# A change to a kernel

A Trainium2 kernel in Tile. Each change is traced through the code before it is run; then its result is given, and at the end why.

## The inputs

From the reference program:

~~~python
D_MODEL = 1024
BATCH = 1
SEQ = 256
DEPTH = 2
GRID_W = 64
CTX_LEN = 256
HEAD_DIM = 64
ATTN_SCALE = HEAD_DIM ** -0.5
CONV_A_CH = D_MODEL // 2
CONV_A_WIDTH = 31
CONV_B_CH = D_MODEL // 2
CONV_B_WIDTH = 3
CONV_SPLITS = [CONV_A_CH, 2 * CONV_A_CH, 2 * CONV_A_CH + CONV_B_CH, 2 * CONV_A_CH + 2 * CONV_B_CH]
CONV_IN_COLS = 2 * CONV_A_CH + 3 * CONV_B_CH
CONV_OUT_ROWS = CONV_A_CH + CONV_B_CH
GQA_Q_HEADS = (D_MODEL // 2) // HEAD_DIM
GQA_KV_HEADS = GQA_Q_HEADS // 4
NA_HEADS = (D_MODEL // 2) // HEAD_DIM
NA_WIN_ROWS = 8
NA_WIN_COLS = 16
Q_BLOCK = 128
ROPE_THETA = 10000.0
ROPE_AXIS_DIM = HEAD_DIM // 2
Q_COLS_C = GQA_Q_HEADS * HEAD_DIM
KV_COLS_C = GQA_KV_HEADS * HEAD_DIM
COLS_D = NA_HEADS * HEAD_DIM
ATTN_SPLITS = [Q_COLS_C, Q_COLS_C + KV_COLS_C, Q_COLS_C + 2 * KV_COLS_C,
               Q_COLS_C + 2 * KV_COLS_C + COLS_D, Q_COLS_C + 2 * KV_COLS_C + 2 * COLS_D]
ATTN_IN_COLS = Q_COLS_C + 2 * KV_COLS_C + 3 * COLS_D
N_GROUPS = 4
DEPTH_2 = 1
def setup_inputs(seed=0):
    out = dict(first_inputs(seed))
    for name, value in second_inputs(seed + 1).items():
        if name != "x":
            out[name + "_2"] = value
    return out
def setup_inputs(seed=0):
    import zlib
    import numpy as np
    out = dict(_drawn_inputs(seed))
    spreads = {}
    factors = {'ctx': 5.836,
     'ada_b': 4.859,
     'conv_a_dw_b': 8.0,
     'conv_a_ln_g': 8.0,
     'conv_a_ln_b': 8.0,
     'q_norm_g': 8.0,
     'k_norm_g': 8.0,
     'na_rel_bias': 8.0,
     'router_b1': 8.0,
     'router_b2': 8.0,
     'b_mod_2': 5.639,
     'norm1_g_2': 6.861,
     'ssm_a_re_2': 64.0,
     'ssm_a_im_2': 64.0,
     'ssm_log_dt_2': 64.0,
     'ssm_b_re_2': 64.0,
     'ssm_b_im_2': 64.0,
     'ssm_c_re_2': 64.0,
     'ssm_c_im_2': 64.0,
     'b_ssm_glu_2': 47.168,
     'kv_norm_g_2': 8.0,
     'idx_k_norm_g_2': 8.0,
     'norm2_g_2': 3.901}
    for name, (base, spread) in spreads.items():
        noise = np.random.default_rng([zlib.crc32(name.encode()), seed]).standard_normal(out[name].shape)
        drawn = base * np.exp(spread * noise) if base else spread * noise
        out[name] = jnp.asarray(drawn.astype(out[name].dtype))
    for name, factor in factors.items():
        out[name] = (out[name] * factor).astype(out[name].dtype)
    return out
~~~

## The kernel

This version passes the check below. Parts that the changes do not touch are left out, as marked.

~~~python
from collections import deque
from contextlib import ExitStack
import numpy as np
import concourse.bass as bass
import concourse.tile as tile
from concourse import mybir
F32 = mybir.dt.float32
F32R = mybir.dt.float32r
I32 = mybir.dt.int32
U32 = mybir.dt.uint32
AF = mybir.ActivationFunctionType
OP = mybir.AluOpType
# ... lines 13 to 15 left out
P = 128
D = 1024
S = 256
NE = 32
# ... lines 20 to 24 left out
EXTRA = (2, 1)
def constants():
    n = np.arange(P)
    parts = {}
# ... lines 29 to 61 left out
class Kernel:
    def __init__(self, ctx, tc, I, out, dbg=None):
# ... lines 64 to 66 left out
        self.cp = ctx.enter_context(tc.tile_pool(name="const", bufs=1))
        self.ring = ctx.enter_context(tc.tile_pool(name="ring", bufs=1))
# ... lines 69 to 72 left out
        self.queue = deque()
        self.deferred = []
        self.bg = []
        self.fillers = deque()
        self.held = None
# ... lines 78 to 80 left out
    def build_stream(self):
        I = self.I
        st = []
        def pk(w, c0, n):
            return w.rearrange("(p k) n -> p k n", p=P)[:, :, c0:c0 + n]
        def kp(w, c0, n):
            return w.rearrange("(k p) n -> p k n", p=P)[:, :, c0:c0 + n]
        def mod(w, sec, halves=(0, 1)):
            for s in sec:
                for h in halves:
                    st.append(("mod", pk(w, s * D + h * 512, 512)))
        ada = [I["ada_w"][0], I["ada_w"][1]]
        wm = I["w_mod_2"][0]
        mod(ada[0], [0, 1])
        cw = I["conv_w_in"][0]
        for s, m in ((1, []), (0, []), (3, [2]), (4, [3]), (2, [4])):
            st.append(("conv", pk(cw, s * 512, 512)))
            mod(ada[0], m)
        st.append(("convo", kp(I["conv_w_out"][0], 0, 512)))
        mod(ada[0], [5], [0])
        st.append(("convo", kp(I["conv_w_out"][0], 512, 512)))
        mod(ada[0], [5], [1])
        mod(ada[1], [0])
        def experts(l):
            for e in range(NE):
                st.append(("gate", I["expert_w_gate"][l][e].rearrange("(p k) n -> p k n", p=P)))
                st.append(("up", I["expert_w_up"][l][e].rearrange("(p k) n -> p k n", p=P)))
                st.append(("down", I["expert_w_down"][l][e].rearrange("(p k) n -> p k n", p=P)))
            for j in range(EXTRA[l]):
                for kind in ("gate", "up", "down"):
                    st.append((kind, (l, j)))
        experts(0)
        mod(ada[1], [1, 2, 3])
        aw = I["attn_w_in"][0]
        for c0, n in ((512, 256), (0, 512), (1280, 512), (1792, 512), (768, 512)):
            st.append(("attn", pk(aw, c0, n)))
        mod(ada[1], [4])
        for h in range(2):
# ... lines 119 to 140 stand in the diff
            st.append(("ffu", pk(I["w_ffn_up_2"][0], j * 512, n)))
            wd = I["w_ffn_down_2"][0]
            st.append(("ffd", wd[j * 512:j * 512 + n, :].rearrange("(k p) n -> p k n", p=P)))
        self.st = st
        self.st_loaded = {}
        self.st_next = 0
        self.st_emit = 0
        self.st_slot = {}
        self.st_free = deque(range(NRING))
        self.st_queue = self.nc.sync
    def st_fill(self):
# ... lines 152 to 159 stand in the diff
                v = self.gather_expert(t, kind, self.ext[l][:, j:j + 1])
            else:
                a, b = ap.shape[1], ap.shape[2]
                v = t[:, 0:a * b].rearrange("p (a b) -> p a b", a=a)
                self.st_queue.dma_start(v, ap)
            self.st_loaded[self.st_emit] = v
            self.st_emit += 1
    def gather_expert(self, t, kind, idx):
        w = self.I["expert_w_" + kind].rearrange("l e (p k) n -> (l e p) (k n)", p=P)
        self.nc.gpsimd.indirect_dma_start(out=t, out_offset=None, in_=w,
                                          in_offset=bass.IndirectOffsetOnAxis(ap=idx, axis=0))
        return t.rearrange("p (k n) -> p k n", k=4 if kind == "down" else 8)
    def w(self, kind):
        i = self.st_next
        assert self.st[i][0] == kind, (self.st[i][0], kind)
        self.st_next += 1
        return self.st_loaded.pop(i), i
    def done(self, *nums):
        self.st_free.extend(self.st_slot.pop(i) for i in nums)
        self.st_fill()
    def push(self, pre, pe):
        self.queue.append((pe, pre() if pre else None))
        while len(self.queue) > LEAD:
            self.pop()
    def pop(self):
        pe, got = self.queue.popleft()
        pe(got)
        self.step()
    def step(self):
# ... lines 189 to 192 left out
        self.tick()
    def after(self, n, f):
        self.deferred.append((n, f))
    def flush(self):
        while self.queue:
            self.pop()
        while self.deferred:
            self.step()
    def tick(self):
        for g in list(self.bg):
            if next(g, self) is self:
                self.bg.remove(g)
    def slowly(self, g, first, n):
        for _ in range(first):
            yield
        for _ in g:
            for _ in range(n):
                yield
    def drain_bg(self):
        while self.bg:
            self.tick()
# ... lines 214 to 220 left out
    def parts(self, hi, lo, x):
        self.act(hi, x, AF.Copy)
        self.tt(lo, x, hi.bitcast(F32), OP.subtract)
    def features(self, w, c0, n, xh, xl, T, post, bank=None):
        nk = w.shape[1]
        def pe(HL):
            H, L = HL
            for b in range((n + P - 1) // P):
                m = min(P, n - b * P)
                cs = slice(b * P, b * P + m)
                a = (bank or self.acc)()
                for k in range(nk):
                    self.mm(a[0:m, 0:T], H[:, k, cs], xh[:, k, 0:T], k == 0, False)
                    self.mm(a[0:m, 0:T], H[:, k, cs], xl[:, k, 0:T], False, False)
                    self.mm(a[0:m, 0:T], L[:, k, cs], xh[:, k, 0:T], False, k == nk - 1)
                post(c0 // P + b, a)
        self.push(lambda: self.split(w[:, :, c0:c0 + n]), pe)
    def tokens(self, w, num, xh, xl, tiles, post, accs=None, first=True, last=True):
        nk, n = w.shape[1], w.shape[2]
        st = accs if accs is not None else {}
        def pe(HL, k):
            H, L = HL
            for t in tiles:
                if t not in st or (accs is None and k == 0):
                    st[t] = self.acc()
                ts = slice(t * P, (t + 1) * P)
                for j in range(2):
                    s, e = first and k + j == 0, last and k + j == nk - 1
                    self.mm(st[t][:, 0:n], xh[:, k + j, ts], H[:, j], s, False)
                    self.mm(st[t][:, 0:n], xl[:, k + j, ts], H[:, j], False, False)
                    self.mm(st[t][:, 0:n], xh[:, k + j, ts], L[:, j], False, e)
                if last and k == nk - 2:
                    post(t, st[t])
            if k == nk - 2 and num is not None:
                self.done(num)
        for k in range(0, nk, 2):
            self.push(lambda k=k: self.split(w[:, k:k + 2]), lambda HL, k=k: pe(HL, k))
# ... lines 258 to 278 left out
    def act(self, out, in_, f, **kw):
        self.nc.scalar.activation(out, in_, f, **kw)
    def tt(self, out, a, b, op):
        self.nc.vector.tensor_tensor(out=out, in0=a, in1=b, op=op)
    def ts(self, out, a, s1, op0, s2=None, op1=None):
        if op1 is None:
            self.nc.vector.tensor_scalar(out=out, in0=a, scalar1=s1, scalar2=None, op0=op0)
        else:
            self.nc.vector.tensor_scalar(out=out, in0=a, scalar1=s1, scalar2=s2, op0=op0, op1=op1)
    def stt(self, out, a, s, b, op0, op1):
        self.nc.vector.scalar_tensor_tensor(out=out, in0=a, scalar=s, in1=b, op0=op0, op1=op1)
# ... lines 290 to 304 left out
    def setup(self):
        nc, I, cp = self.nc, self.I, self.cp
# ... lines 307 to 323 left out
        self.modc = cp.tile([P, 3, 6, 8, 2], F32, name="modc")
        rows = cp.tile([80, P], F32, name="rows")
# ... lines 326 to 336 left out
        self.rows = rows[0:o]
    def setup2(self):
        nc, I, cp = self.nc, self.I, self.cp
        nc.gpsimd.dma_start(self.modb[:, 2], I["b_mod_2"][0].rearrange("(s p k) -> p s k", s=6, p=P))
        self.lncol = cp.tile([P, 4, 2, 8], F32, name="lncol")
        for i, n in enumerate(("ln1_g", "ln1_b", "ln2_g", "ln2_b")):
            nc.gpsimd.dma_start(self.lncol[:, i], I[n].rearrange("l (p k) -> p l k", p=P))
        self.gcol = cp.tile([P, 2, 8], F32, name="gcol")
        nc.gpsimd.dma_start(self.gcol[:, 0], I["norm1_g_2"][0].rearrange("(p k) -> p k", p=P))
        nc.gpsimd.dma_start(self.gcol[:, 1], I["norm2_g_2"][0].rearrange("(p k) -> p k", p=P))
        self.rowt = cp.tile([P, 80], F32, name="rowt")
        self.rb = cp.tile([36, 2], F32, name="rb")
        nc.gpsimd.dma_start(self.rb[0:4], I["router_b1"].rearrange("l n -> n l"))
        nc.gpsimd.dma_start(self.rb[4:36], I["router_b2"].rearrange("l n -> n l"))
        def turn():
            pt = self.pt()
            o = self.rows.shape[0]
            self.tr(pt[:, 0:o], self.rows)
            nc.vector.tensor_copy(self.rowt[:, 0:o], pt[:, 0:o])
        return turn
    def rcol(self, name, i):
        o, n = self.roff[name]
        return self.rowt[:, o + i:o + i + 1]
    def modsec(self, m, s, nsplit=0):
        M = 2 if m == 2 else 4
        cc = self.cc2 if m == 2 else self.cc4
        box = {}
        def job(h, k):
            w, num = box["w"] if k else box.setdefault("w", self.w("mod"))
            sp = k // 2 >= 4 - nsplit
            return (lambda: self.split(w[:, k:k + 2])) if sp else None, lambda HL: pe(HL, w, num, h, k)
        def pe(HL, w, num, h, k):
            if k == 0:
                box["a"] = self.pd() if not self.held or len(self.held) < 2 else self.acc()
            a = box["a"][0:M]
            for j in range(2):
                c = cc[:, k + j]
                if HL:
                    self.mm(a, c, HL[0][:, j], k + j == 0, False)
                    self.mm(a, c, HL[1][:, j], False, k + j == 7)
                else:
# ... lines 378 to 389 stand in the diff
                yield job(h, k)
    def mods(self, m, sec, nsplit=0):
        for s in sec:
            for p in self.modsec(m, s, nsplit):
                self.push(*p)
# ... lines 395 to 403 stand in the diff
            while self.fillers:
                p = next(self.fillers[0], None)
                if p:
                    p[1](None)
                    self.step()
                    break
                self.fillers.popleft()
    def modcol(self, row, M, m, s, hs):
        pt = self.pt()
        for k in range(8):
            v = row[0:M].rearrange("m (p k) -> m k p", k=8)[:, k]
            if hs.start:
                self.mm(pt[hs, k * M:(k + 1) * M], v, self.c("ident")[0:M, 0:M], True, True)
            else:
                self.tr(pt[hs, k * M:(k + 1) * M], v)
        n = M // 2
        v = pt[hs, 0:8 * M].rearrange("p (k i) -> p k i", i=M)
        o = self.modc[hs, m, s, :, 0:n]
        for i in range(n):
            self.tt(o[:, :, i], v[:, :, i], self.modb[hs, m, s], OP.add)
# ... lines 424 to 426 left out
    def put(self, col):
        v = self.small.tile([P, 8], F32, tag="rowcol", bufs=5, name="rowcol")
        self.nc.vector.tensor_copy(v, col)
# ... lines 430 to 432 left out
    def get(self, pool, d, tag, bufs=1):
        t = pool.tile([P, D], F32, tag=tag, bufs=bufs, name=tag)
        self.nc.gpsimd.dma_start(t, d.partition_broadcast(P))
        return t
    def row(self, pool, col, tag, bufs=1):
        return self.get(pool, self.put(col), tag, bufs)
    def bcast_half(self, out, col):
        pd = self.pd()
        for k in range(4):
            self.mm(pd[:, k * P:(k + 1) * P], col[:, k:k + 1].to_broadcast([P, P]), self.c("ident"), True, True)
# ... lines 443 to 449 left out
        st = pool.tile([P, 2, 6], F32, tag="bn", bufs=2, name="bn")
# ... lines 451 to 457 left out
    def fold(self, pool, l, i, m, s_sc, s_sh, n, tag):
        G = pool.tile([P, 2, 2, 8], F32, tag=tag, bufs=1, name=tag)
# ... lines 460 to 465 left out
    def transposed(self, x, T, k, nk=8):
        pt = self.pt()
        for t in range(T):
            self.tr(pt[:, t * P:(t + 1) * P], x[:, t].rearrange("t (p k) -> t k p", k=nk)[:, k])
        return pt
# ... lines 471 to 478 left out
    def prepare(self, pool, x, T, G, xh, xl):
        v = {}
        for k in range(10):
            if k < 8:
                v[k] = pool.tile([P, T * P], F32, tag="v", bufs=3, name="v")
                self.affine(v[k], self.transposed(x, T, k), G, k, T)
            if 1 <= k < 9:
                self.act(xh[:, k - 1], v[k - 1], AF.Copy)
            if k > 1:
                self.tt(xl[:, k - 2], v.pop(k - 2), xh[:, k - 2].bitcast(F32), OP.subtract)
    def conv(self):
        nc, I, tc = self.nc, self.I, self.tc
        with ExitStack() as es:
# ... lines 492 to 495 left out
            xh = pool.tile([P, 8, 512], F32R, name="xh")
            xl = pool.tile([P, 8, 512], F32R, name="xl")
            ya = pool.tile([P, 4, 512], F32, name="ya")
            tmp = pool.tile([P, 4, 2, S], F32, name="tmp")
            es2 = ExitStack()
# ... lines 501 to 511 left out
            G = pool.tile([P, 2, 2, 8], F32, name="G")
# ... lines 513 to 516 left out
            def section(f):
                w, num = self.w("conv")
                def post(c, a):
                    f(c, a.rearrange("p (s t) -> p s t", s=2))
                    if c == 3:
                        self.done(num)
# ... lines 523 to 560 left out
            mods = (p for s in (2, 3, 4) for p in self.modsec(0, s))
# ... lines 562 to 569 left out
            self.drain_bg()
            es2.close()
            mix = es.enter_context(tc.tile_pool(name="mix", bufs=1))
            g1 = [self.row(mix, self.modc[:, 0, 2, :, i], f"g1{i}") for i in range(2)]
            w, num = self.w("convo")
# ... lines 575 to 593 left out
            for c in range(4):
                self.tt(ya[:, c], ya[:, c], rs, OP.mult)
                self.act(ya[:, c], ya[:, c], AF.Silu, scale=self.rcol("conv_a_ln_g", c),
                         bias=self.rcol("conv_a_ln_b", c))
# ... lines 598 to 602 left out
            post = self.mixed(mix, x, 4, 0, g1)
            self.tokens(w[:, 0:4], num, xh, xl, range(4), post(0), accs, False, True)
            w, num = self.w("convo")
# ... lines 606 to 611 left out
    def mixed(self, pool, x, T, l, g1):
        st = pool.tile([P, T, 2, 6], F32, name="bn")
        mv = pool.tile([P, T, 2], F32, name="mv")
        def half(h):
            def post(t, a):
                cs = slice(h * 512, (h + 1) * 512)
                u = pool.tile([P, 512], F32, tag="mo", bufs=2, name="mo")
                self.tt(u, a, g1[t // 2][:, cs], OP.mult)
                if l == 0:
                    self.stt(x[:, t, cs], x[:, t, cs], ALPHA, u, OP.mult, OP.add)
                else:
                    self.tt(x[:, t, cs], x[:, t, cs], u, OP.add)
                self.nc.vector.bn_stats(st[:, t, h], x[:, t, cs])
                if h == 1:
                    self.nc.vector.bn_aggr(mv[:, t], st[:, t])
                    if t == T - 1:
                        self.normed(pool, mv, T, lambda t: x[:, t])
# ... lines 629 to 641 left out
    def mixer_out(self, yh, yl, x, T, l, kind):
        with self.tc.tile_pool(name="mix", bufs=1) as pool:
            g1 = [self.row(pool, self.modc[:, l, 2, :, i], f"g1{i}") for i in range(T // 2)]
            self.folded(l)
            post = self.mixed(pool, x, T, l, g1)
            for h in range(2):
                w, num = self.w(kind)
                self.tokens(w, num, yh, yl, range(T), post(h))
            self.flush()
    def moe(self, l, T):
# ... lines 652 to 654 left out
        if l:
            rows = [self.put(self.lncol[:, 2 + i, l]) for i in range(2)]
        rt = {"wk": self.small.tile([P, 2, T], F32, tag=f"wk{l}", name="wk"),
              "ik": self.small.tile([P, 2, T], I32, tag=f"ik{l}", name="ik")}
        es_rw = ExitStack()
        rp = es_rw.enter_context(tc.tile_pool(name="rw", bufs=1, side="right"))
# ... lines 661 to 663 left out
        with ExitStack() as es:
            mp = es.enter_context(tc.tile_pool(name="moe", bufs=1))
# ... lines 666 to 671 left out
            self.ext[l] = mp.tile([P, 2], I32, name="rows")
            with tc.tile_pool(name="route", bufs=1) as rp:
                self.route(rp, l, T, x, hhl, rt)
            es_rw.close()
            with ExitStack() as es2:
                ep = es2.enter_context(tc.tile_pool(name="exp", bufs=1))
                self.experts(ep, l, T, Y, hhl, rt)
            with ExitStack() as es2:
                ep = es2.enter_context(tc.tile_pool(name="over", bufs=1))
                rv = nc.values_load(rt["nb"][0:1, 0:1], min_val=0, max_val=2 * T,
                                    skip_runtime_bounds_check_because="a count of blocks")
                with tc.If(rv > 0):
                    self.overflow(ep, l, T, rv, hhl, rt)
# ... lines 685 to 708 stand in the diff
                for h in range(2):
                    nc.vector.bn_stats(st[:, t, h], y0[:, h * 512:(h + 1) * 512])
                nc.vector.bn_aggr(mv[:, t], st[:, t])
            self.normed(cp, mv, T, lambda t: ys[t][0])
            if l:
# ... lines 714 to 720 stand in the diff
        i8 = pool.tile([P, 8], U32, tag="pki", name="pki")
        oh = pool.tile([P, NE], F32, tag="pko", name="pko")
        d = pool.tile([P, NE], F32, tag="pkd", name="pkd")
        base = pool.tile([P, 1], F32, tag="pkb", name="pkb")
        tm = pool.tile([P, T, NE], F32, tag="pkt", name="pkt")
# ... lines 726 to 733 left out
        self.stt(rest, oh, -float(SLOTS), rest, OP.mult, OP.add)
# ... lines 735 to 739 left out
        nc.vector.tensor_copy(rows, d[:, 0:1])
        return oh, base
    def route(self, rp, l, T, x, hhl, rt):
# ... lines 743 to 746 left out
        G = self.hG
        hT = rp.tile([P, 8, NT], F32, name="hT")
        for k in range(8):
            self.affine(hT[:, k], self.transposed(x, T, k), G, k, T)
# ... lines 751 to 754 left out
        self.act(LT, a[0:36, 0:NT], AF.Identity, bias=self.rb[:, l:l + 1])
# ... lines 756 to 766 left out
        for _ in range(2):
            self.tt(*los.pop(0), OP.subtract)
        pt = self.pt()
# ... lines 770 to 787 left out
        gi = rp.tile([P, T], F32, name="gi")
# ... lines 789 to 806 left out
        A = rp.tile([P, T, NE], F32, name="A")
# ... lines 808 to 844 left out
        self.g2rows = [self.put(self.modc[:, l, 5, :, i]) for i in range(n)]
    def blocks(self, ep, l, T, rt):
        nc = self.nc
        pr, fi = rt["pr"], rt["fi"]
        self.ts(rt["rest"], rt["cnt"], -float(SLOTS), OP.add)
        keep = ep.tile([P, 2, T], F32, name="keep")
        row = ep.tile([P, 2, T], F32, name="row")
        self.ts(keep, pr, float(SLOTS), OP.is_lt)
        self.stt(row, fi, float(SLOTS), pr, OP.mult, OP.add)
        self.tt(row, row, keep, OP.mult)
        for j in range(EXTRA[l]):
            yield
            e = ep.tile([P, 1], F32, name="e")
            _, base = self.pick(ep, l, T, rt, e, self.ext[l][:, j:j + 1], rt["px"][:, :, j])
            yield
            u = ep.tile([P, 2, T], F32, tag="u", name="u")
            v = ep.tile([P, 2, T], F32, tag="v", name="v")
            self.ts(u, pr, base, OP.subtract)
            self.ts(v, u, 0.0, OP.is_ge)
            self.stt(v, u, float(SLOTS), v, OP.is_lt, OP.mult)
            self.stt(v, fi, e, v, OP.is_equal, OP.mult)
            self.tt(keep, keep, v, OP.add)
            self.stt(u, u, float((NE + j) * SLOTS), v, OP.add, OP.mult)
            self.tt(row, row, u, OP.add)
        nbt = ep.tile([P, NE], F32, name="nbt")
        nbf = ep.tile([P, 2 * T], F32, name="nbf")
        for j in range(2 * T):
            self.ts(nbt, rt["rest"], float(j * SLOTS), OP.is_gt)
            nc.vector.tensor_reduce(out=nbf[:, j:j + 1], in_=nbt, axis=AX.X, op=OP.add)
            if j % 2:
                yield
        nc.vector.tensor_reduce(out=nbt[:, 0:1], in_=nbf, axis=AX.X, op=OP.add)
        nc.vector.tensor_copy(rt["nb"], nbt[:, 0:1])
        self.tt(rt["wk"], rt["wts"], keep, OP.mult)
        nc.vector.tensor_copy(rt["ik"], row)
# ... lines 880 to 899 left out
    def experts(self, ep, l, T, Y, hhl, rt):
# ... lines 901 to 907 left out
        NB = NE + EXTRA[l]
# ... lines 909 to 938 left out
            return [ep.tile([P, 2, 8, P], F32R, tag="xs", bufs=3, name="xs") for _ in range(2)]
        st = {}
# ... lines 941 to 955 left out
        def down(e, wd):
            hs, ls = halves(e)
# ... lines 958 to 969 left out
            w, num = wd
            jobs = []
            for h in range(2):
                cs = slice(h * 512, (h + 1) * 512)
                def end(a, h=h, cs=cs):
                    self.act(lod[hs], a[ls], AF.Copy)
                    self.tt(ysb[hs, cs], a[hs], lod[hs], OP.add)
                    if h == 1:
                        self.done(num)
                        if e % 2:
                            nc.sync.dma_start(Y[(e - 1) * SLOTS:(e + 1) * SLOTS, :], ysb)
                        elif e == NB - 1:
                            nc.sync.dma_start(Y[e * SLOTS:(e + 1) * SLOTS, :], ysb[0:SLOTS])
                jobs += gemm(f"d{h}", lambda: box["hT"], w, 4, cs, self.nsd, end)
# ... lines 984 to 988 left out
        self.push(None, lambda _: [dispatch(cur, OH, k, 4) for k in (4, 5)])
        now = cur
        self.bg += [self.slowly(self.blocks(ep, l, T, rt), 30, 1), self.slowly(self.residual(ep, l, T), 14, 1)]
        if l:
            self.bg.append(self.slowly(self.ssm_tables(), 40, 5))
        full = slice(0, 512)
        behind = None
        for e in range(NB + 1):
            q, j = divmod(e, 4)
            turn, rest = behind or (None, [])
            if e == NB:
                self.push(*turn)
                for p in rest:
                    self.push(*p)
                self.drain_bg()
                break
            hs, ls = halves(e)
            if j == 0:
                now = cur
            xs = now[j // 2][:, j % 2]
            def end_g(a, hs=hs, ls=ls):
                self.act(lo[hs], a[ls], AF.Copy)
                self.tt(g[hs], a[hs], lo[hs], OP.add)
                self.act(sg[hs], g[hs], AF.Silu)
                self.done(ng)
# ... lines 1014 to 1023 stand in the diff
                if e == 0 and i == 0:
                    self.push(None, lambda _, c=cur, o=OH: [dispatch(c, o, k, 4) for k in (6, 7)])
                if i == 1 and turn:
                    self.push(*turn)
            if j == 0 and q + 1 < nq:
                self.push(None, lambda _, q=q: st.update(OH=onehot(q + 1)))
            for p in rest:
                self.push(*p)
            if j >= 2 and q + 1 < nq:
                if j == 2:
                    cur = new_xs()
                n = min(4, NB - 4 * (q + 1))
                for k in range(4 * (j - 2), 4 * (j - 1)):
                    self.push(None, lambda _, k=k, c=cur, n=n: dispatch(c, st["OH"], k, n))
            for p in gemm("u", lambda xs=xs: xs, w, 8, full, self.nsu, end_u):
                self.push(*p)
            behind = down(e, self.w("down"))
        self.flush()
    def overflow(self, ep, l, T, rv, hhl, rt):
        nc, tc, x = self.nc, self.tc, self.x
        hs, ls = slice(0, 64), slice(64, 128)
# ... lines 1045 to 1051 left out
        rows = ep.tile([P, 1], I32, name="rows")
# ... lines 1053 to 1056 left out
        xs = ep.tile([P, 8, P], F32R, name="xs")
# ... lines 1058 to 1061 left out
        def prod(lhs, w, n, cs):
# ... lines 1063 to 1065 left out
            self.act(lo, a[ls], AF.Copy)
            return a
        with tc.For_i(0, rv, 1):
            oh, _ = self.pick(ep, l, T, rt, e, rows, px)
# ... lines 1070 to 1109 left out
    def attn(self):
        nc, I, tc = self.nc, self.I, self.tc
        x = self.x
        with ExitStack() as es:
# ... lines 1114 to 1122 left out
            with tc.tile_pool(name="attni", bufs=1) as ip:
# ... lines 1124 to 1127 left out
            with tc.tile_pool(name="attnr", bufs=1) as hp:
# ... lines 1129 to 1135 left out
            with tc.tile_pool(name="attnh", bufs=1) as hp:
# ... lines 1137 to 1140 left out
    def attn_in(self, pool, x, qT, kT, vc, qdT, kdT, vd):
# ... lines 1142 to 1144 left out
        xh = pool.tile([P, 8, 512], F32R, name="xh")
        xl = pool.tile([P, 8, 512], F32R, name="xl")
        G = self.fold(pool, 0, 2, 1, 1, 0, 2, "G")
# ... lines 1148 to 1196 left out
        w, num = self.w("attn")
        self.tokens(w, num, xh, xl, range(4), post_kv)
        w, num = self.w("attn")
        self.tokens(w, num, xh, xl, range(2), post_q)
        for T, dst in ((512, kdT), (None, None), (S, qdT)):
            w, num = self.w("attn")
# ... lines 1203 to 1205 left out
            def post(c, a, T=T, dst=dst, num=num):
                self.copy(dst[:, c], a[:, 0:T])
                if c == 3:
                    self.done(num)
# ... lines 1210 to 1212 left out
    def heads(self, hp, x, qT, kT, vc, qdT, kdT, vd, oh, ol):
        nc, I = self.nc, self.I
        rb = I["na_rel_bias"]
        bias = hp.tile([P, 8, 2, 4, 64], F32, name="bias")
# ... lines 1217 to 1227 left out
        def head(h, na):
# ... lines 1229 to 1239 left out
            def scores():
# ... lines 1241 to 1243 left out
                for t in range(2):
                    s = self.acc()
                    self.mm(s, q[:, t * P:(t + 1) * P], k, True, not na)
                    if na:
                        self.mm(s[:, 0:S], self.c("flip8"), bias[:, h, t].rearrange("p r c -> p (r c)"), False, True)
                    nc.vector.tensor_reduce(out=m[:, t:t + 1], in_=s, axis=AX.X, op=OP.max)
                    ss.append(s)
                self.ts(m, m, -0.125, OP.mult)
                for t in range(2):
                    p = hp.tile([P, 512], F32, tag="p", bufs=4, name="p")
                    nc.scalar.activation(p, ss[t], AF.Exp, scale=0.125, bias=m[:, t:t + 1],
                                         accum_out=su[:, t:t + 1])
                    ps.append(p)
# ... lines 1257 to 1267 left out
            def values():
# ... lines 1269 to 1271 left out
                self.parts(oh[rs, c], ol[rs, c], pv[rs, 0:S])
# ... lines 1273 to 1275 left out
        for i in range(n + 2):
            if i < n:
                todo[i][0]()
            if 1 <= i < n + 1:
                todo[i - 1][1]()
# ... lines 1281 to 1288 stand in the diff
            self.nc.scalar.activation(hn[:, t], h[:, t], AF.Square, accum_out=ss[:, t:t + 1])
# ... lines 1290 to 1300 stand in the diff
        with ExitStack() as es:
            pool = es.enter_context(tc.tile_pool(name="sec", bufs=1))
            self.dump("x4", h[:, 0:2])
            ath = pool.tile([P, 4, S], F32R, name="ath")
            atl = pool.tile([P, 4, S], F32R, name="atl")
            yh = pool.tile([P, 4, S], F32R, name="yh")
            yl = pool.tile([P, 4, S], F32R, name="yl")
            with ExitStack() as es2:
                q1 = es2.enter_context(tc.tile_pool(name="sec1", bufs=1))
                uh = q1.tile([P, 8, S], F32R, name="uh")
# ... lines 1311 to 1364 stand in the diff
            accs = {}
            for t in range(2):
                for hh in range(2):
                    accs[t, hh] = self.acc()
            ss = pool.tile([P, 2], F32, name="ssf")
            def finish(t, hh, a):
                cs = slice(hh * 512, (hh + 1) * 512)
                u = pool.tile([P, 512], F32, tag="mo", bufs=2, name="mo")
                self.tt(u, a, g2[:, cs], OP.mult)
                self.tt(h[:, t, cs], h[:, t, cs], u, OP.add)
            for j in range(6):
                n = 4 if j < 5 else 2
                (wg, ng), (wu, nu), (wd, nd) = self.w("ffg"), self.w("ffu"), self.w("ffd")
                hv = pool.tile([P, 4, S], F32, tag="hv", bufs=2, name="hv")
                hh_ = pool.tile([P, 4, S], F32R, tag="hh", bufs=2, name="hh")
                hl_ = pool.tile([P, 4, S], F32R, tag="hl", bufs=2, name="hl")
                def post_g(c, a, hv=hv, n=n, ng=ng):
                    self.act(hv[:, c], a[:, 0:S], AF.Silu)
                    if c == n - 1:
                        self.done(ng)
                def post_u(c, a, hv=hv, n=n, nu=nu, hh_=hh_, hl_=hl_):
                    self.tt(hv[:, c], a[:, 0:S], hv[:, c], OP.mult)
                    self.parts(hh_[:, c], hl_[:, c], hv[:, c])
                    if c == n - 1:
                        self.done(nu)
                for c in range(n):
                    self.features(wg, c * P, P, uh, ul, S, post_g, self.pd)
                for c in range(n):
                    self.features(wu, c * P, P, uh, ul, S, post_u, self.pd)
                for hh in range(2):
                    cs = slice(hh * 512, (hh + 1) * 512)
                    last = j == 5
                    def post(t, a, hh=hh, last=last):
                        if last:
                            finish(t, hh, a)
                    self.tokens(wd[:, :, cs], nd if hh else None, hh_, hl_, range(2), post,
                                {t: accs[t, hh] for t in range(2)}, j == 0, last)
            self.flush()
# ... lines 1403 to 1410 left out
    def ssm_tables(self):
# ... lines 1412 to 1428 left out
        oa, _ = self.roff["ssm_a_re_2"]
        ob, _ = self.roff["ssm_a_im_2"]
# ... lines 1431 to 1458 left out
        c0, s0 = pw[:, 0, 0], pw[:, 1, 0]
# ... lines 1460 to 1484 left out
        for i, (x1, x2, op) in enumerate(((bre, bim, OP.subtract), (bim, bre, OP.add))):
            self.tt(t1, x1, cr_b, OP.mult)
            self.tt(t2, x2, ci_b, OP.mult)
            for u in range(2):
                hs = slice(u * 64, (u + 1) * 64)
# ... lines 1490 to 1506 left out
        for k in range(1, 8):
            c0, s0 = pw[:, 0, k - 1], pw[:, 1, k - 1]
# ... lines 1509 to 1539 left out
    def ssm(self, mp, space, xsT, yh, yl):
# ... lines 1541 to 1564 left out
        for it, (half, jj) in enumerate(order):
# ... lines 1566 to 1610 left out
            if jj == 3:
                yield
                for cc in range(2):
                    c = 2 * half + cc
                    self.stt(y[:, cc], xsT[:, c], self.rcol("ssm_d_2", c), y[:, cc], OP.mult, OP.add)
                self.act(y, y, AF.Gelu_apprx_tanh)
                self.parts(yh[:, cs], yl[:, cs], y)
    def middle(self, mp, uh, ul, yh, yl, ath, atl):
# ... lines 1619 to 1628 left out
        xsT = mp.tile([P, 4, S], F32, name="xsT")
        qiT = mp.tile([P, 2, S], F32, name="qiT")
        ckT = mp.tile([P, S], F32, name="ckT")
        kiT = mp.tile([P, S], F32, name="kiT")
        ckv = mp.tile([P, 2, P], F32, name="ckv")
        ki2 = mp.tile([P, 2, 2, 64], F32, name="ki2")
        wi = mp.tile([P, 2, 4], F32, name="wi")
# ... lines 1636 to 1651 stand in the diff
            nc.scalar.activation(sq, a[:, 0:P], AF.Square, accum_out=ss[:, 0:1])
            nc.scalar.activation(sq[:, 0:64], a[:, 384:448], AF.Square, accum_out=ss[:, 1:2])
            r = self.rsqrt(mp, ss[:, 0:1], 1, 1.0 / P, 1e-6, "ra")
            self.stt(ckv[:, t], a[:, 0:P], r, kvg, OP.mult, OP.mult)
            r = self.rsqrt(mp, ss[:, 1:2], 1, 1.0 / 64, 1e-6, "rb")
            for u in range(2):
                self.stt(ki2[:, t, u], a[:, 384:448], r, kig, OP.mult, OP.mult)
# ... lines 1659 to 1665 left out
            self.after(2, turn)
        w2, n2 = self.w("in2")
        for c in range(2):
            self.features(w2, P + c * P, P, uh, ul, S, lambda j, a: self.copy(qiT[:, j - 1], a[:, 0:S]))
        self.tokens(w2, n2, uh, ul, range(2), post_kv)
        w3, n3 = self.w("in2")
        def post_q(c, a):
            self.copy(qT[:, c], a[:, 0:S])
            if c == 3:
                self.done(n3)
# ... lines 1676 to 1687 stand in the diff
        for i in range(2):
            a = self.acc()
            for j in range(2):
                k = 2 * i + j
                self.mm(a[:, j * S:(j + 1) * S], uk[:, k * P:(k + 1) * P], ckT, True, True)
# ... lines 1693 to 1699 left out
        for t, (cs, nk) in enumerate(spans):
            sc = mp.tile([P, S], F32, tag="sc", bufs=2, name="sc")[:, 0:nk]
            for u in range(2):
# ... lines 1703 to 1709 left out
                for g in range(2):
                    h = 2 * g + u
                    self.stt(sc, rl[:, g], wi[:, t, h:h + 1], sc if u + g else cz[:, cs], OP.mult, OP.add)
# ... lines 1713 to 1719 left out
            self.stt(mask[:, cs], mask[:, cs], -BIG, cz[:, cs], OP.mult, OP.add)
# ... lines 1721 to 1762 left out
    def run(self):
        nc, I, tc = self.nc, self.I, self.tc
        self.ext = {}
        self.small = self.ctx.enter_context(tc.tile_pool(name="small", bufs=1))
# ... lines 1767 to 1775 left out
        self.sp = self.es_ssm.enter_context(tc.tile_pool(name="ssm", bufs=1, side="right"))
# ... lines 1777 to 1805 left out
~~~

## The check

Each version is built for the chip and then run in the instruction-level simulator with its race detector on. The run must end, and the outputs must be finite and agree with the reference within bounds. A version can fail by a data race, a semaphore race, a deadlock, NaN or inf, wrong values, a read of memory that it has not written, or a refusal by the build. The simulator fills memory that was never written with NaN and refuses most reads of bytes that still belong to an earlier tile. Tile gives a tile its slot at its first write; tiles of one tag take their slots in the order in which the code first writes them, while other ready work may be reordered; a deadlock over slots is found when the kernel is built. The race detector takes semaphore waits and drains, with what follows from them, as order. Queue order serves between TensorE's matmuls and transposes, except in the row-tile case below; on another engine it does not order a compute instruction's write after an earlier compute instruction's read, whatever the distance. It also counts as data races, when nothing orders them, two engines on one PSUM bank and 32-partition quadrant, reads included; two matmuls from different row tiles of one tiling mode into one bank and quadrant; and two Pool instructions in which different Q7 cores both read or both write the same 16 partitions, the cores being counted from each operand's start partition. A wait on an engine's compute instruction covers its earlier compute instructions. Most reads of SBUF or PSUM bytes last written under another tensor's name are refused, padding included.

## Change 1, to the kernel above

~~~diff
--- before.py
+++ after.py
@@ -119,22 +119,26 @@
             st.append(("attno", kp(I["attn_w_out"][0], h * 512, 512)))
         mod(ada[1], [5])
         experts(1)
-        mod(wm, [0, 1, 2])
+        mod(wm, [0, 1])
         w2 = I["w_in_2"][0]
         st.append(("in2", pk(w2, 0, 512)))
-        st += [("space", None), ("space", None)]
+        st += [("space", F32)] * 3
         for c0, n in ((1024, 452), (512, 512)):
             st.append(("in2", pk(w2, c0, n)))
-        mod(wm, [3, 4, 5])
+        for s, c0 in ((2, 1476), (3, 2500)):
+            for h in range(2):
+                mod(wm, [s], [h])
+                st.append(("in2", pk(w2, c0 + h * 512, 512)))
+        mod(wm, [4])
         wg = I["w_ssm_glu_2"][0]
+        for c0 in (1024, 1536, 0, 512):
+            st.append(("glu", kp(wg, c0, 512)))
+        st.append(("space", F32R))
         for h in range(2):
-            st.append(("in2", pk(w2, 1476 + h * 512, 512)))
-            st.append(("in2", pk(w2, 2500 + h * 512, 512)))
-            st.append(("glu", kp(wg, 1024 + h * 512, 512)))
-            st.append(("glu", kp(wg, h * 512, 512)))
             st.append(("proj", kp(I["w_attn_proj_2"][0], h * 512, 512)))
         for h in range(2):
             st.append(("out2", kp(I["w_out_2"][0], h * 512, 512)))
+        mod(wm, [5])
         for j in range(6):
             n = 512 if j < 5 else 256
             st.append(("ffg", pk(I["w_ffn_gate_2"][0], j * 512, n)))
@@ -152,8 +156,8 @@
         while self.st_emit < len(self.st) and self.st_free and self.st_queue:
             kind, ap = self.st[self.st_emit]
             slot = self.st_slot[self.st_emit] = self.st_free.popleft()
-            t = self.ring.tile([P, 4096], F32, tag=f"w{slot}", name="w")
-            if ap is None:
+            t = self.ring.tile([P, 4096], ap if kind == "space" else F32, tag=f"w{slot}", name="w")
+            if kind == "space":
                 v = t
             elif isinstance(ap, tuple):
                 l, j = ap
@@ -378,12 +382,12 @@
                     self.mm(a, c.bitcast(F32), w[:, k + j], k + j == 0, k + j == 7)
             if k == 6:
                 self.done(num)
-                def end(now):
-                    row = self.small.tile([4, 512], F32, tag="modrow", bufs=1, name="modrow")
+                def end(pool=None):
+                    row = (pool or self.small).tile([4, 512], F32, tag="modrow", bufs=2 if pool else 1, name="modrow")
                     self.act(row[0:M], a, AF.Copy)
                     col = lambda: self.modcol(row, M, m, s, slice(64 * h, 64 * h + 64))
-                    col() if now else self.after(2, col)
-                self.held.append(end) if self.held is not None else end(False)
+                    col() if pool else self.after(2, col)
+                self.held.append(end) if self.held is not None else end()
         for h in range(2):
             box.pop("w", None)
             for k in range(0, 8, 2):
@@ -395,9 +399,9 @@
     def hold(self, n):
         self.held = []
         self.fill(n)
-    def release(self):
+    def release(self, pool):
         for end in self.held:
-            end(True)
+            end(pool)
         self.held = None
     def fill(self, n):
         for _ in range(n):
@@ -685,24 +689,26 @@
         with ExitStack() as es:
             cp = es.enter_context(tc.tile_pool(name="comb", bufs=1))
             ys = [[cp.tile([P, D], F32, tag=f"y{i}", bufs=T, name="y") for i in range(2)] for t in range(T)]
-            if l:
-                rows = [self.get(cp, rows[i], f"row{i}") for i in range(2)]
             for t in range(T):
                 for i in range(2):
                     nc.gpsimd.indirect_dma_start(
                         out=ys[t][i], out_offset=None, in_=Y,
                         in_offset=bass.IndirectOffsetOnAxis(ap=rt["ik"][:, i, t:t + 1], axis=0))
-            g2 = [self.get(cp, self.g2rows[i], f"g2{i}") for i in range(T // 2)]
-            if l == 0:
-                self.fillers.extend(self.modsec(1, s) for s in (1, 2, 3, 4, 5))
-            else:
-                self.fillers.extend(self.modsec(2, s) for s in range(6))
-            self.hold(24)
+                if t == 0:
+                    g2 = [self.get(cp, self.g2rows[i], f"g2{i}") for i in range(T // 2)]
+            if l:
+                rows = [self.get(cp, rows[i], f"row{i}") for i in range(2)]
+            self.fillers.extend(self.modsec(1 + l, s) for s in range(1 - l, 6))
             st = cp.tile([P, T, 2, 6], F32, name="bn")
             mv = cp.tile([P, T, 2], F32, name="mv")
             for t in range(T):
                 y0, y1 = ys[t]
                 self.act(y0, y0, AF.Copy, scale=rt["wk"][:, 0, t:t + 1])
+                if t == 0:
+                    self.st_queue = nc.scalar
+                    self.st_fill()
+                    self.st_queue = nc.sync
+                    self.hold(24 - 8 * l)
                 self.stt(y0, y1, rt["wk"][:, 1, t:t + 1], y0, OP.mult, OP.add)
                 self.tt(y0, y0, g2[t // 2], OP.mult)
                 self.tt(y0, y0, x[:, t], OP.add)
@@ -714,7 +720,8 @@
                 for i, op in enumerate((OP.mult, OP.add)):
                     for t in range(T):
                         self.tt(x[:, t], x[:, t], rows[i], op)
-            self.release()
+            else:
+                self.release(cp)
     def pick(self, pool, l, T, rt, e, rows, px):
         nc = self.nc
         m8 = pool.tile([P, 8], F32, tag="pk8", name="pk8")
@@ -1014,10 +1021,12 @@
             w, ng = self.w("gate")
             jobs = gemm("g", lambda xs=xs: xs, w, 8, full, self.nsg, end_g)
             w, nu = self.w("up")
-            def end_u(a, hs=hs, ls=ls, nu=nu):
+            def end_u(a, hs=hs, ls=ls, nu=nu, e=e):
                 self.act(lo[hs], a[ls], AF.Copy)
                 self.tt(g[hs], a[hs], lo[hs], OP.add)
                 self.tt(g[hs], g[hs], sg[hs], OP.mult)
+                if e == NB - 1:
+                    self.st_queue = None
                 self.done(nu)
             for i, p in enumerate(jobs):
                 self.push(*p)
@@ -1281,8 +1290,6 @@
             if 2 <= i:
                 todo[i - 2][2]()
     def rms_mod(self, pool, h, uh, ul, gi, s_sc, s_sh):
-        A = pool.tile([P, 8], F32, tag="rmA", name="rmA")
-        self.tt(A, self.gcol[:, gi], self.modc[:, 2, s_sc, :, 0], OP.mult)
         hn = pool.tile([P, 2, D], F32, tag="hn", name="hn")
         ss = pool.tile([P, 2], F32, tag="ss2", name="ss2")
         for t in range(2):
@@ -1290,11 +1297,12 @@
         r = self.rsqrt(pool, ss, 2, 1.0 / D, 1e-6, "rm")
         for t in range(2):
             self.ts(hn[:, t], h[:, t], r[:, t:t + 1], OP.mult)
-        for k in range(8):
-            v = pool.tile([P, S], F32, tag="rmv", bufs=2, name="rmv")
-            pt = self.transposed(hn, 2, k)
-            self.ts(v, pt[:, 0:S], A[:, k:k + 1], OP.mult, self.modc[:, 2, s_sh, k, 0:1], OP.add)
-            self.parts(uh[:, k], ul[:, k], v)
+        if self.held:
+            self.release(pool)
+        G = pool.tile([P, 2, 1, 8], F32, tag="rmG", name="rmG")
+        self.tt(G[:, 0, 0], self.gcol[:, gi], self.modc[:, 2, s_sc, :, 0], OP.mult)
+        self.nc.vector.tensor_copy(G[:, 1, 0], self.modc[:, 2, s_sh, :, 0])
+        self.prepare(pool, hn, 2, G, uh, ul)
     def second(self):
         nc, I, tc = self.nc, self.I, self.tc
         h = self.x
@@ -1311,54 +1319,54 @@
                 ul = q1.tile([P, 8, S], F32R, name="ul")
                 with tc.tile_pool(name="rm", bufs=1) as rp:
                     self.rms_mod(rp, h, uh, ul, 0, 1, 0)
-                with tc.tile_pool(name="mid", bufs=1) as mp:
-                    self.middle(mp, uh, ul, yh, yl, ath, atl)
+                mp = es2.enter_context(tc.tile_pool(name="mid", bufs=1))
+                ga, gb, nums = self.middle(mp, uh, ul, yh, yl, ath, atl)
                 self.es_ssm.close()
                 gp = es2.enter_context(tc.tile_pool(name="glu", bufs=1))
-                mh = gp.tile([P, 8, S], F32R, name="mh")
-                ml = gp.tile([P, 8, S], F32R, name="ml")
-                ga = gp.tile([P, 4, S], F32, name="ga")
-                gb = gp.tile([P, 4, S], F32, name="gb")
-                gg = gp.tile([P, 4, S], F32, name="gg")
                 g1 = self.row(gp, self.modc[:, 2, 2, :, 0], "g1")
-                for hh in range(2):
-                    def post_a(j, a):
-                        self.act(ga[:, j], a[:, 0:S], AF.Sigmoid)
-                    def post_b(j, a):
-                        self.act(gb[:, j], a[:, 0:S], AF.Sigmoid)
-                    def post_g(j, a, hh=hh):
-                        self.act(gg[:, j], a[:, 0:S], AF.Sigmoid, bias=self.rcol("b_ssm_glu_2", 8 + 4 * hh + j))
-                        self.tt(ga[:, j], ga[:, j], gg[:, j], OP.mult)
-                    def post_v(j, a, hh=hh):
-                        self.stt(ga[:, j], a[:, 0:S], self.rcol("b_ssm_glu_2", 4 * hh + j), ga[:, j], OP.add, OP.mult)
-                    def post_p(j, a, hh=hh):
-                        self.tt(gb[:, j], a[:, 0:S], gb[:, j], OP.mult)
-                        self.tt(ga[:, j], ga[:, j], gb[:, j], OP.add)
-                        self.parts(mh[:, 4 * hh + j], ml[:, 4 * hh + j], ga[:, j])
-                    for kind, n, xs, f in (("in2", P, (uh, ul), post_a), ("in2", P, (uh, ul), post_b),
-                                           ("glu", S, (yh, yl), post_g), ("glu", S, (yh, yl), post_v),
-                                           ("proj", S, (ath, atl), post_p)):
+                def blocks(kind, xh, xl, n, f):
+                    for hh in range(2):
                         w, num = self.w(kind)
-                        def post(j, a, f=f, num=num):
-                            f(j, a)
+                        def post(j, a, hh=hh, num=num):
+                            f(4 * hh + j, a[:, 0:S])
                             if j == 3:
                                 self.done(num)
                         for c0 in range(0, 512, n):
-                            self.features(w, c0, n, xs[0], xs[1], S, post)
+                            self.features(w, c0, n, xh, xl, S, post)
+                def post_g(j, a):
+                    gg = gp.tile([P, S], F32, tag="gg", bufs=2, name="gg")
+                    self.act(gg, a, AF.Sigmoid, bias=self.rcol("b_ssm_glu_2", 8 + j))
+                    self.tt(ga[:, j], ga[:, j], gg, OP.mult)
+                def post_v(j, a):
+                    self.stt(ga[:, j], a, self.rcol("b_ssm_glu_2", j), ga[:, j], OP.add, OP.mult)
+                def post_p(j, a):
+                    self.tt(gb[:, j], a, gb[:, j], OP.mult)
+                    self.tt(ga[:, j], ga[:, j], gb[:, j], OP.add)
+                    self.parts(mh[:, j], ml[:, j], ga[:, j])
+                blocks("glu", yh, yl, S, post_g)
+                blocks("glu", yh, yl, S, post_v)
+                while self.queue:
+                    self.pop()
+                self.drain_bg()
+                space, n5 = self.w("space")
+                mh, ml = (space[:, i * 2048:(i + 1) * 2048].rearrange("p (j t) -> p j t", j=8) for i in range(2))
+                blocks("proj", ath, atl, S, post_p)
                 for hh in range(2):
-                    w, num = self.w("out2")
+                    w, n = self.w("out2")
                     def post(t, a, hh=hh):
                         cs = slice(hh * 512, (hh + 1) * 512)
                         u = gp.tile([P, 512], F32, tag="mo", bufs=2, name="mo")
                         self.tt(u, a, g1[:, cs], OP.mult)
                         self.tt(h[:, t, cs], h[:, t, cs], u, OP.add)
-                    self.tokens(w, num, mh, ml, range(2), post)
+                    self.tokens(w, n, mh, ml, range(2), post)
                 self.flush()
+                self.done(*nums, n5)
         self.dump("h1", h[:, 0:2])
         with ExitStack() as es:
             pool = es.enter_context(tc.tile_pool(name="ffn", bufs=1))
             uh = pool.tile([P, 8, S], F32R, name="uh")
             ul = pool.tile([P, 8, S], F32R, name="ul")
+            self.hold(8)
             self.rms_mod(pool, h, uh, ul, 1, 4, 3)
             g2 = self.row(pool, self.modc[:, 2, 5, :, 0], "g2")
             fg = self.load_bcast(pool, I["final_g_2"], "fg")
@@ -1636,16 +1644,19 @@
         sq = mp.tile([P, P], F32, name="sq")
         ss = mp.tile([P, 2], F32, name="ss")
         w, num = self.w("in2")
-        (space1, num1), (space2, num2) = self.w("space"), self.w("space")
+        (space1, num1), (space2, num2), (space3, num3) = (self.w("space") for _ in range(3))
+        ga, gb = (space3[:, i * 2048:(i + 1) * 2048].rearrange("p (j t) -> p j t", j=8) for i in range(2))
         qT, kT, V = (space2[:, i * 1024:(i + 1) * 1024] for i in range(3))
         qT, kT = (v.rearrange("p (j t) -> p j t", j=4) for v in (qT, kT))
         V = V.rearrange("p (t d) -> p t d", t=2)
         mask = space2[:, 3072:3072 + 3 * P]
+        scan = []
         def post_xs(c, a):
             self.copy(xsT[:, c], a[:, 0:S])
             if c == 3:
                 self.done(num)
-                self.bg.append(self.ssm(mp, space1, xsT, yh, yl))
+                scan.append(self.ssm(mp, space1, xsT, yh, yl))
+                self.bg += scan
         for c in range(4):
             self.features(w, c * P, P, uh, ul, S, post_xs)
         def post_kv(t, a):
@@ -1676,12 +1687,25 @@
                 self.bg.append(self.dsa(mp, cz, uk, uv, qiT, ckT, kiT, wi, qT, kT, V, mask, ath, atl))
         for c in range(4):
             self.features(w3, c * P, P, uh, ul, S, post_q)
+        mods = (p for q in (2, 3) for p in self.modsec(2, q))
+        for dst in (ga, gb):
+            for hh in range(2):
+                for _ in range(4):
+                    self.push(*next(mods))
+                w4, n4 = self.w("in2")
+                def post(j, a, dst=dst, hh=hh, n4=n4):
+                    self.act(dst[:, 4 * hh + j], a[:, 0:S], AF.Sigmoid)
+                    if j == 3:
+                        self.done(n4)
+                for c in range(4):
+                    self.features(w4, c * P, P, uh, ul, S, post)
+        self.mods(2, [4])
         while self.queue:
             self.pop()
-        self.fill(24)
-        self.flush()
-        self.drain_bg()
-        self.done(num1, num2)
+        while scan[0] in self.bg:
+            self.tick()
+        self.done(num1)
+        return ga, gb, (num2, num3)
     def dsa(self, mp, cz, uk, uv, qiT, ckT, kiT, wi, qT, kT, V, mask, ath, atl):
         nc = self.nc
         spans = [(slice(0, P), P), (slice(P, 3 * P), S)]
~~~

### Trace

1. The hunks in order.
- `build_stream`: reorders the second model's entries, with three F32 spaces, one F32R space, and the w_mod_2 sections split as [0,1], [2], [3], [4], [5].
- `st_fill`: a space takes its dtype from the entry.
- `modsec.end`: takes a pool, and tag `modrow` has bufs 2 there.
- `release(pool)`: passes the pool to each end.
- `moe` combine: a new fillers range, `hold(24 - 8 * l)`, a refill on the scalar queue, and release only for l = 0.
- `end_u`: sets `st_queue = None` at the last block.
- `rms_mod`: releases held ends, builds `G` [P,2,1,8], and calls `prepare`.
- `second`: pool `mid` stays open, mh/ml live in a space slot, `blocks` replaces the loops, and `hold(8)` comes before the ffn norm.
- `middle`: ga/gb sit in space3, sections 2, 3 and 4 come through `modsec`/`mods`, `fill(24)` goes, and only the scan is drained.

2. Stream entries against consumers. Each section has two halves, so it takes 2 "mod" entries and yields 2 × 4 = 8 jobs. The wm entries are 4+2+2+2+2 = 12. The consumers are `hold(16)` with 4, the `mods` generator for q in (2, 3) with 4, `self.mods(2, [4])` with 2, and `hold(8)` with 2. That is 12, so no unseen line can take another without breaking the kind assert in `w`.

3. Order of kinds. After [0,1] come in2, space ×3, in2 and in2, and `middle` takes w, three spaces, w2 and w3. Then four times 2 jobs' weights are wanted against 1 entry per half. `mod(wm, [s], [h])` is one entry, and `for _ in range(4): self.push(*next(mods))` is one half, which calls `w("mod")` once at k = 0. Then comes one in2. The two sides match. Next are mod [4] ×2, glu ×4, space, proj ×2, out2 ×2 and mod [5] ×2, which the code follows in that order. `blocks("glu", ..., post_g)` takes 1024 and 1536, and post_v takes 0 and 512, each matching its bias columns.

4. Loader pause. At e = NB-1, `end_u` clears `st_queue`, so `done` only frees slots. The down of that block is two entries after its gate and is normally already loaded; NRING's value is left out. In `moe`, `self.st_queue = nc.scalar` with `self.st_fill()` comes before `hold`, so the mod weights exist before `w("mod")`.

5. Held ends. For l = 1, 16 jobs leave 4 ends. The first two banks come from `pd()` and the rest from `acc()`. In `rms_mod` each end copies its bank into a `modrow` slot and transposes it at once, so two slots rotate without a cycle. `if self.held` holds, and `release` sets `held = None`. Later `modsec` calls therefore take the `after(2, col)` path.

6. `G` and `prepare`. T = 2 gives v [P,256], and G[:,0,0] and G[:,1,0] are both written just before. The body of `affine` is left out. xh/xl [P,8,256] fit the loops for k = 0, 1..8 and 9. Sections 0 and 1 are in modc by then, since release precedes the multiply.

7. F32R space. mh and ml are written by `parts` through `act` and `tensor_tensor` as F32R, for j = 0..7, before `tokens` reads them. Nothing unwritten is read there. The slots of ga/gb and space2 are freed only at `self.done(*nums, n5)` after `flush`. `drain_bg()` comes before the proj reads ath/atl. Pool `mid` is open throughout. The order holds. The totals of `mid` plus `glu` cannot be formed from the printed lines.

8. Which section does each filler job write? The deque for l = 1 gets `self.modsec(1 + l, s) for s in range(1 - l, 6)`, that is, six generators with m = 2 and s = 0,1,2,3,4,5. Each s is bound when `modsec` is called. `hold(16)` runs 8 jobs of s = 0; the next `next` gives None and a `popleft`; then 8 jobs of s = 1 run. Left over are the exhausted s = 1 and the untouched s = 2, 3, 4, 5.

9. `middle` no longer calls `fill`. It builds fresh generators, `self.modsec(2, q)` for 2 and 3, and `self.mods(2, [4])`. Neither touches the deque. In the earlier version, `hold(24)` and `fill(24)` used all 48 jobs. Could another line drop s = 2..4? The printed code of `second` has none. A clear in `moe`, `middle` or `run` between the two former fills would already have broken the earlier `fill(24)`, and the diff adds none.

10. At the ffn, `self.hold(8)` calls `fill(8)`. `next(self.fillers[0], None)` on s = 1 gives None and a popleft, and then s = 2 supplies all 8 jobs. The assert in `w("mod")` passes because only the kind is compared, so the weights of section 5 are multiplied under s = 2. On release in `rms_mod`, `o = self.modc[hs, m, s, :, 0:n]` writes modc[:, 2, 2] with bias `modb[hs, 2, 2]`. G reads sections 4 and 3, both of which `middle` wrote, so the norm itself is sound.

11. The next line is `g2 = self.row(pool, self.modc[:, 2, 5, :, 0], "g2")`. The writers of modc[:, 2, 5] would be a modcol with m = 2 and s = 5, but that generator is still unstarted third behind s = 2 in the deque. `put` then runs `tensor_copy(v, col)` on bytes of `modc` that no instruction wrote. Line 325 allocates `modc` in a bufs=1 pool, and nothing printed fills it. A memset among the left-out setup lines would turn this into wrong values, since g2 would be missing section 5.

12. Ranking. The section mix-up is certain on every schedule, and no earlier place gives a certain fault. The forecast is a read of the never-written part of `modc` at the g2 row. The NaN fill behind it would otherwise spread through `self.tt(u, a, g2[:, cs], OP.mult)` to the output, so NaN is the neighbouring label.

Verdict before the run: it reads memory that it has not written, or goes out of bounds (chance of passing: 4 in 100).

### Result

The version read memory that it had not written, or went out of bounds.

~~~text
RuntimeError: Attempt to read data for sbuf tensor modc_103 (id: 18) accessed memory that's uninitialized
~~~

## Trying a fix

Steps 8 to 11 found this fault. `modc_103` is the `modc` tile whose section 5 of model 2 the g2 row's `put` reads unwritten. The repair must make `hold(8)` start section 5, so the deque is queued only with sections that `middle` does not build.

~~~diff
--- before.py
+++ after.py
@@ -699,5 +699,5 @@
             if l:
                 rows = [self.get(cp, rows[i], f"row{i}") for i in range(2)]
-            self.fillers.extend(self.modsec(1 + l, s) for s in range(1 - l, 6))
+            self.fillers.extend(self.modsec(1 + l, s) for s in ((0, 1, 5) if l else range(1, 6)))
             st = cp.tile([P, T, 2, 6], F32, name="bn")
             mv = cp.tile([P, T, 2], F32, name="mv")
~~~

For l = 1 the deque holds 24 jobs: `hold(16)` takes sections 0 and 1, and `hold(8)` takes section 5 with its two stream entries. The release in `rms_mod` then writes `modc[:, 2, 5]` before g2 reads it. Layer 0 keeps range(1, 6), and no tile or slot is added. The remaining risk is a race or wrong value in the feed-forward part, hidden because the earlier run stopped; a pass is expected. Chance of passing: 87 in 100.

The patched version passed the check.

The pass confirms that queueing section 5 for `hold(8)` cures the fault, and with the values in bounds it shows the rest of the change sound in the simulator; the patched version was not run on a chip. It adds no order and gives up nothing of the change. The try states that `put` makes the read; the message names no reader, so that stays an inference from the code.

## Why change 1 failed

The rule that decides the case is the simulator's refusal of never-written bytes; the missing writer follows from the code. In the earlier kernel `hold(24)` and `fill(24)` ran all 48 jobs in stream order, so section 5 was written before its reader.

By the code a chip would be harmed: `g2` would scale the ffn output from stale bytes. Not run on a chip.

The trace in hindsight. The forecast was right. Steps 8 to 10 decided it, and they hold.

Step 3 is false in "four times 2 jobs' weights are wanted": each of the four trips pushes 4 jobs, `for _ in range(4)`, and takes one weight entry. Step 11 is false in "Line 325 allocates `modc`": counting from the left-out marks of the kernel above, it is line 324. Step 1 is false in "a new fillers range": the line is rewritten, but for both values of `l` it queues the same sections as before. Step 5 is too wide in "Later `modsec` calls therefore take the `after(2, col)` path": `hold(8)` sets `held` to a list again, so the ends of its jobs are held until the second `rms_mod`.

Step 4's "normally already loaded" was a guess, with NRING left out. Step 9 leaned on unseen lines not clearing the deque; the patched version's pass supports it. Step 11 left open a memset in the omitted setup; the message settles that none covered the bytes read.

To carry over. When a change takes some items out of a shared deque and builds them elsewhere, list what the deque still holds at each later draw and match each item's index, not just its kind, to the weight stream and to the slice its reader expects.
